# A change to a kernel

A Trainium2 kernel in raw Bass. Each change is traced through the code before it is run; then its result is given, and at the end why.

## The inputs

From the reference program:

~~~python
D_MODEL = 1024
BATCH = 1
SEQ = 512
DEPTH = 1
HEAD_DIM = 64
D_MIX = D_MODEL
D_ATTN = D_MIX // 2
D_SGU = D_MIX - D_ATTN
N_ATTN_HEADS = D_ATTN // HEAD_DIM
N_SGU_GROUPS = D_SGU // HEAD_DIM
SGU_GROUP_DIM = D_SGU // N_SGU_GROUPS
D_IN_PROJ = 3 * D_ATTN + 2 * D_SGU
DILATED_BRANCHES = ((128, 1), (512, 4), (2048, 16))
SGU_CHUNK = 128
D_FF = 4 * D_MODEL
N_REL_BUCKETS = 32
REL_MAX_DISTANCE = 1024
RMS_EPS = 1e-6
LN_EPS = 1e-5
NEG_INF = -1e30
DEPTH_2 = 2
CHUNK = 64
EPS = 1e-6
D_CONV = D_MODEL // 2
N_CONV_GROUPS = 4
CONV_WIDTH = 31
D_POOL = D_MODEL // 2
POOL_WINDOWS = (2, 4, 8, 16)
N_POOL_GROUPS = len(POOL_WINDOWS)
POOL_GROUP = D_POOL // N_POOL_GROUPS
HG_HEADS = 8
HG_DK = D_MODEL // HG_HEADS
HG_DV = HG_DK
D_HG = HG_HEADS * HG_DK
D_FF_2 = -(-8 * D_MODEL // (3 * 256)) * 256
N_EVEN = (DEPTH_2 + 1) // 2
N_ODD = DEPTH_2 // 2
_drawn_inputs = setup_inputs
def setup_inputs(seed=0):
    out = dict(first_inputs(seed))
    for name, value in second_inputs(seed + 1).items():
        if name != "x":
            out[name + "_2"] = value
    return out
def setup_inputs(seed=0):
    import zlib
    import numpy as np
    out = dict(_drawn_inputs(seed))
    spreads = {}
    factors = {'sgu_ln_b': 4.551,
     'cp_dw_b_2': 8.0,
     'cp_ln_g_2': 3.489,
     'cp_ln_b_2': 8.0,
     'cp_pool_scale_2': 2.801,
     'hg_gn_g_2': 3.664}
    for name, (base, spread) in spreads.items():
        noise = np.random.default_rng([zlib.crc32(name.encode()), seed]).standard_normal(out[name].shape)
        drawn = base * np.exp(spread * noise) if base else spread * noise
        out[name] = __import__('jax').numpy.asarray(drawn.astype(out[name].dtype))
    for name, factor in factors.items():
        out[name] = (out[name] * factor).astype(out[name].dtype)
    return out
~~~

## The kernel

This version passes the check below. Parts that the changes do not touch are left out, as marked.

~~~python
import math
from contextlib import ExitStack
import numpy as np
import concourse.bass as bass
from concourse import mybir
ALU = mybir.AluOpType
ACT = mybir.ActivationFunctionType
F32 = mybir.dt.float32
F32R = mybir.dt.float32r
I32 = mybir.dt.int32
P = 128
SEQ = 512
D = 1024
KT = D // P
TT = SEQ // P
HEAD_DIM = 64
D_ATTN = D // 2
PAIRS = D_ATTN // P
N_HEADS = D_ATTN // HEAD_DIM
# ... lines 20 to 24 left out
POOL_WINDOWS = (2, 4, 8, 16)
POOL_PAD = 16
HG_HEADS = D // P
# ... lines 28 to 35 left out
COPIES = 16
# ... lines 37 to 39 left out
AHEAD = 2
# ... lines 41 to 53 left out
VECTORS = (("g_pre_mix", 8), ("g_post_mix", 8), ("g_pre_ffn", 8), ("g_post_ffn", 8),
# ... lines 55 to 57 left out
COL = {}
for _name, _n in VECTORS:
    COL[_name] = sum(n for _, n in VECTORS[:len(COL)])
N_VEC = sum(n for _, n in VECTORS)
class Banks:
# ... lines 63 to 66 left out
    def stage(self, name, uses, repeats=1):
        n = [0] * 8
        for tag, b in uses:
            n[b] += 1
            self.first[name, tag] = (b, self.count[b] + n[b])
        for tag, b in uses:
            self.per[name, tag] = n[b]
        for b in range(8):
            self.count[b] += n[b] * repeats
    def bank(self, name, tag):
        return self.first[name, tag][0]
    def nth(self, name, tag, turn=0):
        k = self.first[name, tag][1]
        return k if isinstance(turn, int) and turn == 0 else turn * self.per[name, tag] + k
    def before(self, name, tag, turn=0):
        return self.nth(name, tag, turn) - 1
# ... lines 83 to 95 stand in the diff
    out = [(("h", h, m), 4 * h + m) for h in range(2) for m in range(4)]
    b.stage("wout", out)
# ... lines 98 to 113 left out
    b.stage("hgin", up, HG_HEADS)
    b.stage("hg", [("vt", 5), ("own", 7)] + [(("s", i), (4, 5, 7)[i % 3]) for i in range(len(LEVELS))]
# ... lines 116 to 121 left out
def build(nc, x, w, vec, sgu_w, sgu_b, rel_bias, dw_w, pool_w, ident_c, onehot_c, lnmult_c,
          poolinv_c, mask_c, diag_c, scratch, out):
    banks = bank_plan()
    nth, before = banks.nth, banks.before
    with ExitStack() as ctx:
        def sb(name, shape, dt=F32, scope=ctx):
            return scope.enter_context(nc.sbuf_tensor(name, shape, dt))
        def sem(name):
            return ctx.enter_context(nc.semaphore(name))
# ... lines 131 to 133 left out
        xT = sb("xT", [P, KT, SEQ])
        h_hi = sb("h_hi", [P, KT, SEQ], F32R)
        h_lo = sb("h_lo", [P, KT, SEQ], F32R)
        ident = sb("ident", [P, P])
        ones = sb("ones", [P, P])
        vecs = sb("vecs", [P, N_VEC])
# ... lines 140 to 142 left out
        lbt = sb("lbt", [P, 8, HG_HEADS])
        hcol = sb("hcol", [P, HG_HEADS, 4])
# ... lines 145 to 147 left out
        rs = sb("rs", [P, SEQ])
        sq = sb("sq", [P, 2, SEQ])
        ss = sb("ss", [P, SEQ])
        with ExitStack() as s:
            xin = sb("xin", [P, TT, D], scope=s)
            onehot = sb("onehot", [N_BUCKETS, 1024], scope=s)
            lnmult = sb("lnmult", [N_HEADS, 1024], scope=s)
            relrow = sb("relrow", [N_HEADS, 1024], scope=s)
# ... lines 156 to 158 left out
        with ExitStack() as s:
            btab = sb("btab", [P, N_HEADS, SKEW], scope=s)
            with ExitStack() as before_zv:
                vrows = sb("vrows", [N_VEC, P], scope=before_zv)
                trows = sb("trows", [TAPS * 4, P], scope=before_zv)
                relb = sb("relb", [N_BUCKETS, N_HEADS], scope=before_zv)
# ... lines 165 to 167 left out
                xdiag = sb("xdiag", [P, TT, P], scope=before_zv)
            k_lo = sb("k_lo", [P, 2, SEQ], F32R, scope=s)
            vT = sb("vT", [P, SEQ], scope=s)
# ... lines 171 to 182 stand in the diff
            gv = sb("gv", [P, 4, SEQ], scope=s)
            sgub = sb("sgub", [P, 4, P], scope=s)
# ... lines 185 to 235 left out
        ps = ctx.enter_context(nc.psum_tensor("ps", [P, 8, 512], F32))
        def bank(stage, tag):
            return ps[:, banks.bank(stage, tag), :]
        filled = [sem(f"filled{b}") for b in range(8)]
        drained = [sem(f"drained{b}") for b in range(8)]
        x_in = [sem(f"x_in{t}") for t in range(TT)]
# ... lines 242 to 246 left out
        xdiag_ready = sem("xdiag_ready")
        sgu_in = sem("sgu_in")
        poolw_in = sem("poolw_in")
        rel_out = sem("rel_out")
        btab_in = [sem(f"btab_in{g}") for g in range(2)]
        rel_in = sem("rel_in")
# ... lines 253 to 256 left out
        set_up = sem("set_up")
        lb_step = sem("lb_step")
        lb_exp = sem("lb_exp")
        sq_ready = sem("sq_ready")
        sq_used = sem("sq_used")
# ... lines 262 to 267 stand in the diff
        sgu_step = sem("sgu_step")
        sgu_sq = sem("sgu_sq")
# ... lines 270 to 346 left out
        def _(sp):
# ... lines 348 to 469 left out
        def _(pool):
# ... lines 471 to 525 left out
        def _(act):
            act.preload_act_table_set(LOG_TABLES)
            def split(first, j, turn=0, per=0):
# ... lines 529 to 532 left out
                act.activation(whi[:, u % RING, :, :], raw[:, u % RING, :, :], ACT.Copy).then_inc(unit_hi, 1)
            def square(i, k, tile):
                if k >= 2:
                    act.wait_ge(sq_used, KT * (i - 1) + k - 1)
                act.activation(sq[:, k % 2, :], tile, ACT.Square).then_inc(sq_ready, 1)
            def inv_rms(i):
# ... lines 539 to 543 left out
                act.activation(rs[:, :], rs[:, :], ACT.Exp, scale=-0.5).then_inc(rs_ready, 1)
            def h_parts(n, i, ready, name, off=0, units={}):
                for k in range(KT):
# ... lines 547 to 549 left out
                    c = COL[name] + off + k
                    act.activation(h_hi[:, k, :], xT[:, k, :], ACT.Copy, scale=vecs[:, c:c + 1]).then_inc(hi_ready, 1)
                    square(i, k, xT[:, k, :])
# ... lines 553 to 556 left out
            act.wait_ge(set_up, 3)
            for t in range(TT):
                act.wait_ge(x_in[t], 16)
                if t:
                    act.wait_ge(xss_ready, t)
                act.activation(xsq[:, :], xin[:, t, :], ACT.Square, accum_out=xss[:, t:t + 1]).then_inc(xss_ready, 1)
                act.wait_ge(xss_ready, t + 1)
                act.activation(xrs[:, t:t + 1], xss[:, t:t + 1], ACT.Ln, bias=eps6[:, :], scale=1.0 / D)\
# ... lines 565 to 579 stand in the diff
                act.wait_ge(filled[m], nth("zv", ("m", m)))
# ... lines 581 to 593 stand in the diff
            split(U_QKV, 1)
            act.wait_ge(filled[5], nth("zvnorm", "var"))
            act.activation(rs[:, :], bank("zvnorm", "var"), ACT.Ln, bias=eps5[:, :], scale=1.0 / (4 * P))\
                .then_inc(drained[5], 1)
            act.wait_ge(drained[5], nth("zvnorm", "var"))
            act.activation(rs[:, :], rs[:, :], ACT.Exp, scale=-0.5).then_inc(rs_ready, 1)
            split(U_QKV, 2)
            split(U_QKV, 3)
            def drain_qkv(stage, turn, p):
                for e in range(2):
                    own, other = own_rows(e), own_rows(1 - e)
                    for m, dst in ((1, k_his), (0, q_parts)):
                        act.wait_ge(filled[m], nth(stage, ("m", m), turn))
                        act.activation(dst[own, e, :], bank(stage, ("m", m))[own], ACT.Copy,
                                       scale=HEAD_DIM ** -0.5 if m == 0 else 1.0).then_inc(qk_hi, 1)
                    act.wait_ge(qk_hi, p * 6 + (3 * e + 1))
# ... lines 610 to 619 stand in the diff
            def attend(p, u_count, units, before_it, following=None):
                act.wait_ge(filled[6], nth("att", "vtok", p))
                act.activation(vtok[:, :], bank("att", "vtok"), ACT.Copy).then_inc(drained[6], 1)
# ... lines 623 to 627 left out
                for i in range(8):
                    act.wait_ge(neg_ready, p * 8 + (i + 1))
                    act.activation(prob[:, i % 2, :], sbias[:, i % 2, :], ACT.Exp, bias=nmax[:, i:i + 1],
# ... lines 631 to 633 left out
                    if i == 1:
                        act.wait_ge(sg_ready, p + 1)
                        act.activation(tile_of(m_hi, 4 + p), ug[:, :], ACT.Copy).then_inc(sg_hi, 1)
                        if before_it is not None:
                            pair_out(before_it)
                if following is not None:
                    drain_qkv("qkv", following, following + 1)
            u_first = nth("qkv0", ("m", 3))
            attend(0, u_first, lambda i: split(U_QKV + 4, i), None, 0)
            with act.Fori(0, PAIRS - 2) as r:
# ... lines 644 to 649 stand in the diff
                    act.wait_ge(drained[b], nth("ffndown", ("d", k // 4, k % 4), FFN_GROUPS - 1))
                    square(3, k, acc[:, k, :])
            def wout_squares(tiles):
                for k in tiles:
                    b = banks.bank("wout", ("h", k // 4, k % 4))
# ... lines 655 to 666 left out
            def ffn_up(j0, g, turn_of_bank, par, turn=0, per=0, begin=0, middle=None):
# ... lines 668 to 672 left out
                for m in range(4):
                    act.wait_ge(drained[banks.bank(stage, ("m", m))], nth(stage, ("m", m), turn_of_bank))
# ... lines 675 to 736 left out
            for j in range(4):
                cg, cb = COL["cp_ln_g_2"] + j, COL["cp_ln_b_2"] + j
                act.wait_ge(cln_y, j + 1)
                act.activation(csq[:, j, :], conv[:, j, :], ACT.Silu, bias=vecs[:, cb:cb + 1],
                               scale=vecs[:, cg:cg + 1]).then_inc(cs_ready, 1)
# ... lines 742 to 839 left out
            act.activation(yrs[:, :], yrs[:, :], ACT.Exp, scale=-0.5).then_inc(yrs_ready, 1)
# ... lines 841 to 846 left out
        def _(pe):
            def unit(first, j, xh, xl, kts, stage, tags, starts, stops, turn=0, per=0, order=(0, 1, 2, 3), use=None,
# ... lines 849 to 856 left out
                for a, m in tiles[part]:
                    if wait_tile and m == order[0]:
                        wait_tile(a)
                    b = banks.bank(stage, tags[m])
                    if starts and a == 0:
                        pe.wait_ge(drained[b], before(stage, tags[m], use))
                    for i, (wt, xt) in enumerate(((wlo, xh), (whi, xl), (whi, xh))):
                        last = stops and a == 1 and i == 2
                        mm = pe.matmul(ps[:, b, :], wt[:, s, a, m * P:(m + 1) * P], xt[:, kts[a], :],
                                       start=starts and a == 0 and i == 0, stop=last)
                        if not begun:
                            mm.then_inc(unit_begun, 1)
                            begun = True
                        if last:
                            mm.then_inc(filled[b], 1)
            def group(first, j0, stage, tags, turn=0, per=0, order=(0, 1, 2, 3), use=None, n=None, between=None,
                      halfway=None):
                for j in range(4):
# ... lines 875 to 881 stand in the diff
                        unit(first, j0 + j, h_hi, h_lo, (2 * j, 2 * j + 1), stage, tags, j == 0, j == 3, turn, per, order,
                             use, tile if n is not None else None, j == 3 and n is None, part)
# ... lines 884 to 887 left out
            def keep_clock(b, n):
                for _ in range(n):
                    pe.matmul(ps[:, b, 0:P], ident[:, :], ident[:, :], start=True, stop=True)
            def norm_sum(i):
                b = banks.bank(f"norm{i}", "sum")
                pe.wait_ge(drained[b], before(f"norm{i}", "sum"))
                if i in (1, 3):
                    pe.wait_ge(sq_used, KT * i - 1)
                    pe.matmul(ps[:, b, :], ones[:, :], ss[:, :], start=True, stop=False)
                    pe.wait_ge(sq_ready, KT * i)
                    pe.matmul(ps[:, b, :], ones[:, :], sq[:, (KT - 1) % 2, :], start=False, stop=True).then_inc(filled[b], 1)
                else:
# ... lines 900 to 905 stand in the diff
            for i in range(2):
# ... lines 907 to 920 stand in the diff
            pe.transpose(bank("small", "taps")[:, 0:4 * TAPS], trows[:, :], ident[0:4 * TAPS, 0:4 * TAPS])\
                .then_inc(filled[5], 1)
            for i in range(2):
                pe.wait_ge(drained[4 + i], before("small", f"ws{i}"))
# ... lines 925 to 936 stand in the diff
                    pe.wait_ge(gsum_step, 3)
                    pe.matmul(bank("zvnorm", "mean"), ones[:, :], gsum[:, :], start=True, stop=True).then_inc(filled[4], 1)
                if j == 1:
                    pe.wait_ge(drained[5], before("zvnorm", "var"))
                    pe.wait_ge(gsum_step, 6)
                    pe.matmul(bank("zvnorm", "var"), ones[:, :], gsum[:, :], start=True, stop=True).then_inc(filled[5], 1)
            group(U_QKV, 0, "qkv0", up_tags, between=sgu_sums)
            for j in range(4):
                pe.wait_ge(drained[4 + j], before("sgu", ("vt", j)))
                pe.wait_ge(sgu_y, j + 1)
# ... lines 947 to 960 stand in the diff
                b = banks.bank("att", ("s", i))
                if t == 0:
# ... lines 963 to 965 left out
                pe.wait_ge(drained[b], before("att", ("s", i), p))
                pe.matmul(ps[:, b, :], q_parts[:, e, cols], k_lo[:, e, :], start=True, stop=False)
                pe.matmul(ps[:, b, :], q_parts[:, e, cols], k_his[:, e, :], start=False, stop=True).then_inc(filled[b], 1)
            def values_turned(p):
                pe.wait_ge(drained[2], nth("qkv0", ("m", 2)) + p)
                pe.wait_ge(drained[6], before("att", "vtok", p))
                for t in range(TT):
                    mm = pe.transpose(ps[:, 6, t * P:(t + 1) * P], vT[:, t * P:(t + 1) * P], ident[:, :])
                mm.then_inc(filled[6], 1)
            def pair_out(p):
                pe.wait_ge(onorm_ready, p * 2 + 2)
                pe.wait_ge(drained[7], before("att", "oT", p))
                for t in range(TT):
                    mm = pe.transpose(ps[:, 7, t * P:(t + 1) * P], onorm[:, t, :], ident[:, :])
                mm.then_inc(filled[7], 1)
            def attend(p, units, before_it, following=None):
                def turn(i):
                    pe.wait_ge(prob_ready, p * 8 + (i + 1))
                    pe.wait_ge(drained[6], before("att", ("t", i), p))
                    for k in range(TT):
                        mm = pe.transpose(ps[:, 6, k * P:(k + 1) * P], prob[:, i % 2, k * P:(k + 1) * P], ident[:, :])
                    mm.then_inc(filled[6], 1)
                def values(i):
# ... lines 989 to 991 left out
                    if t == 0:
                        pe.wait_ge(drained[7], before("att", ("o", e), p))
                    for k in range(TT):
                        mm = pe.matmul(ps[:, 7, cols], probT[:, i % 2, k * P:(k + 1) * P],
                                       vtok[:, k * P + HEAD_DIM * e:k * P + HEAD_DIM * (e + 1)],
                                       start=k == 0, stop=k == TT - 1)
                    if t == TT - 1:
                        mm.then_inc(filled[7], 1)
# ... lines 1000 to 1041 left out
            def head_units(j0, j, part, turn=0, per=0):
                unit(U_QKV + j0, j, h_hi, h_lo, (2 * j, 2 * j + 1), "qkv", up_tags, j == 0, j == 3, turn, per,
# ... lines 1044 to 1049 left out
            def wout_early(j, part):
# ... lines 1051 to 1053 left out
                    pe.wait_ge(drained[7], nth("att", "oT", 1))
                if j < 3:
# ... lines 1056 to 1061 stand in the diff
                attend(r + 1, lambda j, part: head_units(8, j, part, r, 4), r, r + 2)
            attend(PAIRS - 1, wout_early, PAIRS - 2)
# ... lines 1064 to 1098 left out
            def pool_product(j):
                b = banks.bank("cpin", ("pool", j))
                pe.wait_ge(drained[b], before("cpin", ("pool", j)))
                pe.wait_ge(pdiff_ready, j + 1)
                pe.matmul(ps[:, b, :], poolw[:, j, :], pdiff[:, j, :], start=True, stop=True).then_inc(filled[b], 1)
            def conv_taps(lo, hi):
                for i in range(lo, hi):
                    mm = pe.matmul(bank("cpin", "conv"), tapdiag[:, i, :], apad[:, 3, i:i + SEQ],
# ... lines 1107 to 1160 left out
            def core(n, dense, before_it):
# ... lines 1162 to 1168 left out
                for t in range(TT):
                    mm = pe.transpose(ps[:, 5, t * P:(t + 1) * P], iT[:, t * P:(t + 1) * P], ident[:, :])
# ... lines 1171 to 1174 left out
                for t in range(TT):
                    mm = pe.matmul(ps[:, 7, t * P:(t + 1) * P], kk[:, t * P:(t + 1) * P], qh[:, t * P:(t + 1) * P],
                                   start=True, stop=True)
                mm.then_inc(filled[7], 1)
                for i in range(L):
# ... lines 1180 to 1186 left out
                    for t in range(TT):
                        mm = pe.matmul(ps[:, b, t * 64:(t + 1) * 64], kk[:, t * P:(t + 1) * P],
# ... lines 1189 to 1193 left out
                for t in range(3):
                    mm = pe.transpose(ps[:, 5, t * P:(t + 1) * P], kk[:, t * P:(t + 1) * P], ident[:, :])
# ... lines 1196 to 1199 left out
                for t in range(3):
                    mm = pe.matmul(ps[:, 6, t * P:(t + 1) * P], keT[:, t * P:(t + 1) * P], vh[:, t * P:(t + 1) * P], start=True, stop=True)
# ... lines 1202 to 1208 left out
                for t in range(TT):
                    cols = slice(t * P, (t + 1) * P)
                    mm = pe.matmul(ps[:, 6, cols], vh[:, t * P:(t + 1) * P], score[:, cols], start=True, stop=t == 0)
                    if t:
                        mm = pe.matmul(ps[:, 6, cols], state[:, (t - 1) * P:t * P], qd[:, cols], start=False, stop=True)
# ... lines 1214 to 1244 left out
            def out_half(h, t):
                b = banks.bank("end", ("y", t, h))
                pe.wait_ge(drained[b], before("end", ("y", t, h)))
                for k in range(4):
                    pe.wait_ge(y_ready, 4 * h + k + 1)
                    mm = pe.transpose(ps[:, b, k * P:(k + 1) * P], yT[:, 4 * h + k, t * P:(t + 1) * P], ident[:, :])
# ... lines 1251 to 1257 left out
            for t in range(TT):
                mm = pe.matmul(ps[:, 7, t:t + 1], ss[:, t * P:(t + 1) * P], ones[:, 0:1], start=True, stop=True)
# ... lines 1260 to 1262 left out
        def _(dve):
# ... lines 1264 to 1266 left out
            def col(name, k):
                return vecs[:, COL[name] + k:COL[name] + k + 1]
            def lo_part(n, k, name, off=0):
                dve.wait_ge(hi_ready, KT * n + k + 1)
# ... lines 1271 to 1273 left out
            def sum_square(i, k):
                if k:
                    dve.wait_ge(sq_ready, KT * (i - 1) + k + 1)
                if k == 1:
                    dve.tensor_tensor(ss[:, :], sq[:, 0, :], sq[:, 1, :], ALU.add).then_inc(sq_used, 2)
                elif k:
                    dve.wait_ge(sq_used, KT * (i - 1) + k)
                    dve.tensor_tensor(ss[:, :], ss[:, :], sq[:, k % 2, :], ALU.add).then_inc(sq_used, 1)
# ... lines 1282 to 1293 left out
            def post_normed(i, rs_n, gain, name):
                dve.wait_ge(rs_ready, rs_n)
                dve.sem_inc(sq_used, 1)
                for k in range(KT + 2):
                    if k < KT:
                        dve.scalar_tensor_tensor(out=acc[:, k, :], in0=acc[:, k, :], scalar=col(gain, k), in1=rs[:, :],
                                                 op0=ALU.mult, op1=ALU.mult).then_inc(post_step, 1)
                        dve.wait_ge(post_step, KT * i + k + 1)
                        dve.tensor_tensor(xT[:, k, :], xT[:, k, :], acc[:, k, :], ALU.add).then_inc(x_ready, 1)
                    if 1 <= k <= KT:
                        lo_part(i + 1, k - 1, name)
                    if k >= 2:
                        sum_square(2 * i + 2, k - 2)
# ... lines 1307 to 1327 stand in the diff
            for i in range(2):
# ... lines 1329 to 1362 stand in the diff
                    ready(m)
                    if m > 1:
                        dve.wait_ge(step, done + m - 1)
                    dve.tensor_tensor(total, tiles[:, 0, :] if m == 1 else total, tiles[:, m, :], ALU.add).then_inc(step, 1)
            sum_tiles(gsum[:, :], gv, lambda m: dve.wait_ge(drained[m], nth("zv", ("m", m))), gsum_step, 0)
            dve.wait_ge(filled[4], nth("zvnorm", "mean"))
            for m in range(4):
                dve.scalar_tensor_tensor(out=gv[:, m, :], in0=bank("zvnorm", "mean"), scalar=-1.0 / (4 * P), in1=gv[:, m, :],
                                         op0=ALU.mult, op1=ALU.add).then_inc(sgu_step, 1)
            dve.wait_ge(sgu_step, 4)
            dve.sem_inc(drained[4], 1)
            sum_tiles(gsum[:, :], sgu_vt, lambda m: dve.wait_ge(sgu_sq, m + 1), gsum_step, 3)
            dve.wait_ge(rs_ready, 1)
            for m in range(4):
                dve.tensor_tensor(gv[:, m, :], gv[:, m, :], rs[:, :], ALU.mult).then_inc(sgu_step, 1)
                dve.wait_ge(sgu_step, 5 + m)
                dve.tensor_scalar(gv[:, m, :], gv[:, m, :], col("sgu_ln_g", m), col("sgu_ln_b", m), ALU.mult, ALU.add)\
                    .then_inc(sgu_y, 1)
            def qk_low(e, p):
                own, other = own_rows(e), own_rows(1 - e)
                dve.wait_ge(qk_hi, p * 6 + 3 * e + 1)
                dve.tensor_tensor(k_lo[own, e, :], ps[own, 1, :], k_his[own, e, :].bitcast(F32), ALU.subtract)\
                    .then_inc(qk_lo, 1)
                dve.wait_ge(qk_hi, p * 6 + 3 * e + 2)
                dve.scalar_tensor_tensor(out=q_parts[other, e, :], in0=ps[own, 0, :], scalar=HEAD_DIM ** -0.5,
                                         in1=q_parts[own, e, :].bitcast(F32), op0=ALU.mult, op1=ALU.subtract)\
                    .then_inc(qk_lo, 1)
                if e:
                    dve.wait_ge(qk_lo, p * 4 + 4)
                    dve.sem_inc(drained[0], 1)
                    dve.sem_inc(drained[1], 1)
            for e in range(2):
# ... lines 1395 to 1406 stand in the diff
                dve.tensor_tensor(ug[:, :], ug[:, :], tile_of(gv, p), ALU.mult).then_inc(sg_ready, 1)
            def sgu_low(p):
# ... lines 1409 to 1416 stand in the diff
                dve.wait_ge(filled[b], nth("att", ("s", i), p))
                tab = btab[:, 2 * p + e, (3 - t) * P:(3 - t) * P + SEQ]
                dve.tensor_tensor_reduce(sbias[:, i % 2, :], ps[:, b, :], tab, 1.0, -3e38, ALU.add, ALU.max,
# ... lines 1420 to 1422 left out
            def normal(e, p):
                cols = slice(HEAD_DIM * e, HEAD_DIM * (e + 1))
                dve.wait_ge(prob_ready, p * 8 + 4 * e + 4)
                dve.reciprocal(rden[:, 4 * e:4 * e + 4], den[:, 4 * e:4 * e + 4]).then_inc(den_inv, 1)
                dve.wait_ge(den_inv, p * 2 + e + 1)
                dve.wait_ge(filled[7], nth("att", ("o", e), p))
                dve.tensor_tensor(onorm[:, :, cols], ps[:, 7, :].rearrange("p (t f) -> p t f", f=P)[:, :, cols],
                                  rden[:, 4 * e:4 * e + 4].unsqueeze(2).broadcast_to([P, TT, HEAD_DIM]), ALU.mult)\
                    .then_inc(drained[7], 1)
                dve.wait_ge(drained[7], nth("att", ("o", e), p))
                dve.sem_inc(onorm_ready, 1)
            def pair_low(p):
                dve.wait_ge(o_hi, p + 1)
                dve.tensor_tensor(m_lo[:, p, :], ps[:, 7, :], m_hi[:, p, :].bitcast(F32), ALU.subtract)\
                    .then_inc(drained[7], 1)
            def attend(p):
# ... lines 1439 to 1463 left out
                turned(7)
                if p + 1 < PAIRS:
# ... lines 1466 to 1477 stand in the diff
                dve.tensor_copy(acc[:, k, :], ps[:, b, :]).then_inc(drained[b], 1)
                if k % 4:
# ... lines 1480 to 1484 left out
            def ffn_up(g, turn_of_bank, par):
                stage = "ffn0" if isinstance(g, int) and g == 0 else "ffnup"
                def hidden(m):
                    b = banks.bank(stage, ("m", m))
                    dve.wait_ge(filled[b], nth(stage, ("m", m), turn_of_bank))
                    dve.scalar_tensor_tensor(out=relu[:, m % 2, :], in0=ps[:, b, :], scalar=0.0, in1=rs[:, :],
                                             op0=ALU.max, op1=ALU.mult).then_inc(drained[b], 1)
                def parts(m):
                    dve.wait_ge(drained[banks.bank(stage, ("m", m))], nth(stage, ("m", m), turn_of_bank))
# ... lines 1494 to 1497 left out
                    dve.tensor_tensor(m_lo[:, 4 * par + m, :], hid[:, m % 2, :], m_hi[:, 4 * par + m, :].bitcast(F32),
                                      ALU.subtract).then_inc(hid_lo, 1)
# ... lines 1500 to 1815 left out
def constants():
# ... lines 1817 to 1825 left out
    lnmult = np.where(seen > 0, np.log(np.maximum(seen, 1)), -1e30).astype(np.float32)
# ... lines 1827 to 1831 left out
    inv = np.stack([1.0 / np.minimum(np.arange(POOL_PAD) + 1, w) for w in POOL_WINDOWS]).astype(np.float32)
# ... lines 1833 to 1842 left out
def kernel(**inputs):
# ... lines 1844 to 1856 left out
    vec = take("in_vectors", np.concatenate([get[name].reshape(-1, P) for name, _ in VECTORS]))
# ... lines 1858 to 1867 left out
~~~

## The check

Each version is built for the chip and then run in the instruction-level simulator with its race detector on. The run must end, and the outputs must be finite and agree with the reference within bounds. A version can fail by a data race, a semaphore race, a deadlock, NaN or inf, wrong values, a read of memory that it has not written, or a refusal by the build. The simulator fills memory that was never written with NaN and refuses most reads of bytes that still belong to an earlier tile.

## Change 1, to the kernel above

~~~diff
--- before.py
+++ after.py
@@ -83,13 +83,13 @@
 def bank_plan():
     b = Banks()
     up = [(("m", m), m) for m in range(4)]
-    b.stage("start", [("vec", 4), ("rel0", 6), ("rel1", 7)] + [(("h", k), k) for k in range(KT)])
+    b.stage("start", [("vec", 4), ("rel0", 6), ("rel1", 7)] + [(("x", k), k) for k in range(KT)]
+            + [("rs", 4), (("tmp", 0), 5), (("tmp", 1), 6)])
     b.stage("zv", up)
     b.stage("small", [("taps", 5), ("ws0", 4), ("ws1", 5)])
-    b.stage("x", [(("x", k), 4 + k % 4) for k in range(KT)])
     b.stage("zvnorm", [("mean", 4), ("var", 5)])
     b.stage("qkv0", up)
-    b.stage("sgu", [(("vt", j), 4 + j) for j in range(4)] + [(("mix", j), 4 + j) for j in range(4)])
+    b.stage("sgu", [(("vt", j), 4 + j) for j in range(4)] + [(("mix", j), 6 + j % 2) for j in range(4)])
     b.stage("qkv", up, PAIRS - 1)
     b.stage("att", [("vtok", 6)] + [(("s", i), 4 + i % 2) for i in range(8)]
             + [(("t", i), 6) for i in range(8)] + [(("o", e), 7) for e in range(2)] + [("oT", 7)], PAIRS)
@@ -171,12 +171,11 @@
             ug = sb("ug", [P, SEQ], scope=s)
             with ExitStack() as before_pairs:
                 sgu_vt = sb("sgu_vt", [P, TT, SEQ], scope=before_pairs)
-                wsT = sb("wsT", [P, 8, P], scope=before_pairs)
-            sbias = sb("sbias", [P, 2, SEQ], scope=s)
-            prob = sbias
+            sbias = prob = sq
             probT = sb("probT", [P, 2, SEQ], scope=s)
             vtok = sb("vtok", [P, SEQ], scope=s)
             onorm = sb("onorm", [P, TT, P], scope=s)
+            wsT = sb("wsT", [P, 8, P], scope=s)
             q_parts = sb("q_parts", [P, 2, SEQ], F32R, scope=s)
             k_his = sb("k_his", [P, 2, SEQ], F32R, scope=s)
             gsum = ug
@@ -262,6 +261,8 @@
         rs_ready = sem("rs_ready")
         hi_ready = sem("hi_ready")
         lo_ready = sem("lo_ready")
+        h32_ready = sem("h32_ready")
+        h32_lo = sem("h32_lo")
         post_step = sem("post_step")
         x_ready = sem("x_ready")
         gelu_v = sem("gelu_v")
@@ -565,15 +566,24 @@
                     .then_inc(xrs_ready, 1)
                 act.wait_ge(xrs_ready, 2 * t + 1)
                 act.activation(xrs[:, t:t + 1], xrs[:, t:t + 1], ACT.Exp, scale=-0.5).then_inc(xrs_ready, 1)
-            for u in range(AHEAD):
+            def first_unit(u):
                 act.wait_ge(unit_in[u], 32)
                 act.activation(whi[:, u, :, :], raw[:, u, :, :], ACT.Copy).then_inc(unit_hi, 1)
-            act.wait_ge(drained[4], nth("start", "vec"))
-            for k in range(KT):
-                act.wait_ge(filled[k], nth("start", ("h", k)))
-                c = COL["g_pre_mix"] + k
-                act.activation(h_hi[:, k, :], bank("start", ("h", k)), ACT.Copy, scale=vecs[:, c:c + 1])\
-                    .then_inc(hi_ready, 1)
+            def x_copied(k):
+                act.wait_ge(filled[k], nth("start", ("x", k)))
+                act.activation(xT[:, k, :], bank("start", ("x", k)), ACT.Copy).then_inc(drained[k], 1)
+            def first_hi(k):
+                act.wait_ge(h32_ready, k + 1)
+                act.activation(h_hi[:, k, :], bank("start", ("tmp", k % 2)), ACT.Copy).then_inc(hi_ready, 1)
+            first_unit(0)
+            x_copied(6)
+            x_copied(2)
+            x_copied(3)
+            first_hi(0)
+            first_unit(1)
+            x_copied(7)
+            for k in range(1, KT):
+                first_hi(k)
             for j in range(4):
                 split(U_ZV, j)
             for m in range(4):
@@ -581,13 +591,6 @@
                 act.activation(gv[:, m, :], bank("zv", ("m", m)), ACT.Gelu_apprx_tanh).then_inc(drained[m], 1)
             act.preload_act_table_set(LOG_TABLES)
             split(U_QKV, 0)
-            act.wait_ge(lb_step, 3)
-            act.activation(lbt[:, 2, :], lbt[:, 1, :], ACT.Exp).then_inc(lb_exp, 1)
-            act.activation(lbt[:, 4, :], lbt[:, 3, :], ACT.Exp).then_inc(lb_exp, 1)
-            for k in range(1, KT, 2):
-                b = banks.bank("x", ("x", k))
-                act.wait_ge(filled[b], nth("x", ("x", k)))
-                act.activation(xT[:, k, :], bank("x", ("x", k)), ACT.Copy).then_inc(drained[b], 1)
             for m in range(4):
                 act.wait_ge(sgu_step, m + 1)
                 act.activation(sgu_vt[:, m, :], gv[:, m, :], ACT.Square).then_inc(sgu_sq, 1)
@@ -610,10 +613,10 @@
                     act.activation(k_his[other, e, :], k_his[own, e, :].bitcast(F32), ACT.Copy).then_inc(qk_hi, 1)
                 act.wait_ge(filled[2], nth(stage, ("m", 2), turn))
                 act.activation(vT[:, :], bank(stage, ("m", 2)), ACT.Copy).then_inc(drained[2], 1)
+            drain_qkv("qkv0", 0, 0)
             for j in range(4):
                 act.wait_ge(filled[4 + j], nth("sgu", ("vt", j)))
                 act.activation(sgu_vt[:, j, :], bank("sgu", ("vt", j)), ACT.Copy).then_inc(drained[4 + j], 1)
-            drain_qkv("qkv0", 0, 0)
             def pair_out(p):
                 act.wait_ge(filled[7], nth("att", "oT", p))
                 act.activation(tile_of(m_hi, p), bank("att", "oT"), ACT.Copy).then_inc(o_hi, 1)
@@ -644,6 +647,9 @@
                 attend(r + 1, r + (u_first + 1), lambda i: split(U_QKV + 8, i, r, 4), r, r + 1)
             attend(PAIRS - 1, u_first + PAIRS - 1, lambda i: split(U_WOUT, i) if i < 3 else None, PAIRS - 2)
             pair_out(PAIRS - 1)
+            act.wait_ge(lb_step, 3)
+            act.activation(lbt[:, 2, :], lbt[:, 1, :], ACT.Exp).then_inc(lb_exp, 1)
+            act.activation(lbt[:, 4, :], lbt[:, 3, :], ACT.Exp).then_inc(lb_exp, 1)
             def acc_squares(tiles):
                 for k in tiles:
                     b = 4 + k % 4
@@ -875,7 +881,7 @@
                     def tile(a, j=j):
                         k = 2 * j + a
                         if n == 0:
-                            pe.wait_ge(drained[k], nth("start", ("h", k)))
+                            pe.wait_ge(h32_lo, k + 1)
                         else:
                             pe.wait_ge(lo_ready, KT * (n - 1) + k + 1)
                     for part in (slice(0, 4), slice(4, 8)) if j == 3 and halfway else (slice(0, 8),):
@@ -900,6 +906,9 @@
                     pe.wait_ge(sq_used, KT * i)
                     pe.matmul(ps[:, b, :], ones[:, :], ss[:, :], start=True, stop=True).then_inc(filled[b], 1)
             up_tags = [("m", m) for m in range(4)]
+            pe.wait_ge(set_up, 1)
+            for _ in range(8):
+                pe.matmul(ps[:, 0, 0:P], ones[:, :], ones[:, :], start=True, stop=True)
             pe.wait_ge(gains_in, 16 * 2)
             pe.transpose(bank("start", "vec")[:, 0:N_VEC], vrows[:, :], ident[0:N_VEC, 0:N_VEC]).then_inc(filled[4], 1)
             pe.wait_ge(rel_in, 16 * 3)
@@ -907,14 +916,18 @@
                 pe.matmul(bank("start", f"rel{i}")[0:N_HEADS, :], relb[:, :], onehot[:, i * 512:(i + 1) * 512],
                           start=True, stop=True).then_inc(filled[6 + i], 1)
             for t in range(TT):
-                pe.wait_ge(xdiag_ready, t + 1)
-                for k in range(KT):
+                pe.wait_ge(x_in[t], 16)
+                for k in (4, 0, 5, 2, 6, 1, 3, 7):
                     if t == 0:
-                        pe.wait_ge(drained[k], before("start", ("h", k)))
-                    mm = pe.matmul(ps[:, k, t * P:(t + 1) * P], xin[:, t, k * P:(k + 1) * P], xdiag[:, t, :],
-                                   start=True, stop=True)
+                        pe.wait_ge(drained[k], before("start", ("x", k)))
+                    mm = pe.transpose(ps[:, k, t * P:(t + 1) * P], xin[:, t, k * P:(k + 1) * P], ident[:, :])
                     if t == TT - 1:
                         mm.then_inc(filled[k], 1)
+            pe.wait_ge(drained[4], before("start", "rs"))
+            for t in range(TT):
+                pe.wait_ge(xdiag_ready, t + 1)
+                mm = pe.matmul(ps[:, 4, t * P:(t + 1) * P], ones[:, :], xdiag[:, t, :], start=True, stop=True)
+            mm.then_inc(filled[4], 1)
             group(U_ZV, 0, "zv", up_tags, n=0)
             pe.wait_ge(small_in, 16 * 2)
             pe.wait_ge(drained[5], before("small", "taps"))
@@ -925,12 +938,6 @@
                 for g in range(4):
                     mm = pe.transpose(ps[:, 4 + i, g * P:(g + 1) * P], wsin[:, 4 * i + g, :], ident[:, :])
                 mm.then_inc(filled[4 + i], 1)
-            for k in range(KT):
-                b = banks.bank("x", ("x", k))
-                pe.wait_ge(drained[b], before("x", ("x", k)))
-                for t in range(TT):
-                    mm = pe.transpose(ps[:, b, t * P:(t + 1) * P], xin[:, t, k * P:(k + 1) * P], ident[:, :])
-                mm.then_inc(filled[b], 1)
             def sgu_sums(j):
                 if j == 0:
                     pe.wait_ge(drained[4], before("zvnorm", "mean"))
@@ -947,14 +954,17 @@
                 for t in range(TT):
                     mm = pe.transpose(ps[:, 4 + j, t * P:(t + 1) * P], gv[:, j, t * P:(t + 1) * P], ident[:, :])
                 mm.then_inc(filled[4 + j], 1)
-            for j in range(4):
-                pe.wait_ge(drained[4 + j], before("sgu", ("mix", j)))
-                for t in range(TT):
-                    for e in range(2):
-                        mm = pe.matmul(ps[HEAD_DIM * e:HEAD_DIM * (e + 1), 4 + j, t * P:(t + 1) * P],
-                                       sgu_vt[:, j, t * P + HEAD_DIM * e:t * P + HEAD_DIM * (e + 1)],
-                                       wsT[:, 2 * j + e, :], start=True, stop=True)
-                mm.then_inc(filled[4 + j], 1)
+            def mixes():
+                for j in range(4):
+                    b = banks.bank("sgu", ("mix", j))
+                    pe.wait_ge(drained[4 + j], nth("sgu", ("vt", j)))
+                    pe.wait_ge(drained[b], before("sgu", ("mix", j)))
+                    for t in range(TT):
+                        for e in range(2):
+                            mm = pe.matmul(ps[HEAD_DIM * e:HEAD_DIM * (e + 1), b, t * P:(t + 1) * P],
+                                           sgu_vt[:, j, t * P + HEAD_DIM * e:t * P + HEAD_DIM * (e + 1)],
+                                           wsT[:, 2 * j + e, :], start=True, stop=True)
+                    mm.then_inc(filled[b], 1)
             def scores(i, p):
                 e, t = i // 4, i % 4
                 cols = slice(t * P, (t + 1) * P)
@@ -1056,6 +1066,7 @@
                     out_unit(U_WOUT, "wout", j, part)
             scores(0, 0)
             scores(1, 0)
+            mixes()
             values_turned(0)
             attend(0, lambda j, part: head_units(4, j, part), None, 1)
             with pe.Fori(0, PAIRS - 2) as r:
@@ -1307,21 +1318,51 @@
             dve.wait_ge(gains_in, 16 * 2)
             dve.wait_ge(filled[4], nth("start", "vec"))
             dve.tensor_copy(vecs[:, :], bank("start", "vec")[:, 0:N_VEC]).then_inc(drained[4], 1)
-            for t in range(TT):
+            def token_scales(t):
                 dve.wait_ge(xrs_ready, 2 * t + 2)
                 dve.tensor_scalar(xdiag[:, t, :], ident[:, :], xrs[:, t:t + 1], None, ALU.mult).then_inc(xdiag_ready, 1)
-                if t == 0:
-                    dve.wait_ge(rel_in, 16 * 3)
-                    for i in range(2):
-                        dve.wait_ge(filled[6 + i], nth("start", f"rel{i}"))
-                        dve.tensor_tensor(relrow[:, i * 512:(i + 1) * 512], bank("start", f"rel{i}")[0:N_HEADS, :],
-                                          lnmult[:, i * 512:(i + 1) * 512], ALU.add).then_inc(drained[6 + i], 1)
+            def x_copied(k):
+                dve.wait_ge(filled[k], nth("start", ("x", k)))
+                dve.tensor_copy(xT[:, k, :], bank("start", ("x", k))).then_inc(drained[k], 1)
+            token_scales(0)
+            dve.wait_ge(rel_in, 16 * 3)
+            for i in range(2):
+                dve.wait_ge(filled[6 + i], nth("start", f"rel{i}"))
+                dve.tensor_tensor(relrow[:, i * 512:(i + 1) * 512], bank("start", f"rel{i}")[0:N_HEADS, :],
+                                  lnmult[:, i * 512:(i + 1) * 512], ALU.add).then_inc(drained[6 + i], 1)
+            token_scales(1)
+            token_scales(2)
+            x_copied(4)
+            x_copied(0)
+            token_scales(3)
+            x_copied(5)
+            x_copied(1)
+            def scaled(k):
+                b = banks.bank("start", ("tmp", k % 2))
+                dve.wait_ge(drained[k], nth("start", ("x", k)))
+                if k < 2:
+                    dve.wait_ge(drained[b], before("start", ("tmp", k)))
+                else:
+                    dve.wait_ge(h32_lo, k - 1)
+                dve.scalar_tensor_tensor(out=ps[:, b, :], in0=xT[:, k, :], scalar=col("g_pre_mix", k),
+                                         in1=bank("start", "rs"), op0=ALU.mult, op1=ALU.mult).then_inc(h32_ready, 1)
+            def first_lo(k):
+                dve.wait_ge(hi_ready, k + 1)
+                dve.tensor_tensor(h_lo[:, k, :], bank("start", ("tmp", k % 2)), h_hi[:, k, :].bitcast(F32), ALU.subtract)\
+                    .then_inc(h32_lo, 1)
             dve.wait_ge(drained[4], nth("start", "vec"))
+            dve.wait_ge(filled[4], nth("start", "rs"))
+            scaled(0)
             for k in range(KT):
-                dve.wait_ge(hi_ready, k + 1)
-                dve.scalar_tensor_tensor(out=h_lo[:, k, :], in0=bank("start", ("h", k)), scalar=col("g_pre_mix", k),
-                                         in1=h_hi[:, k, :].bitcast(F32), op0=ALU.mult, op1=ALU.subtract)\
-                    .then_inc(drained[k], 1)
+                if k + 1 < KT:
+                    scaled(k + 1)
+                first_lo(k)
+            dve.wait_ge(h32_ready, KT)
+            dve.sem_inc(drained[4], 1)
+            dve.wait_ge(h32_lo, KT)
+            for b in (5, 6):
+                dve.sem_inc(filled[b], 1)
+                dve.sem_inc(drained[b], 1)
             dve.wait_ge(filled[5], nth("small", "taps"))
             dve.tensor_copy(taps[:, :, :], bank("small", "taps")[:, 0:4 * TAPS].rearrange("p (t j) -> p t j", j=4))\
                 .then_inc(drained[5], 1)
@@ -1329,34 +1370,6 @@
                 dve.wait_ge(filled[4 + i], nth("small", f"ws{i}"))
                 dve.tensor_copy(wsT[:, 4 * i:4 * i + 4, :], bank("small", f"ws{i}").rearrange("p (g t) -> p g t", t=P))\
                     .then_inc(drained[4 + i], 1)
-            logits = [vecs[:, COL["hg_lb_logits_2"] + i * HG_HEADS:COL["hg_lb_logits_2"] + (i + 1) * HG_HEADS]
-                      for i in range(2)]
-            top, less, ex, tot, inv, p0, p1, lb = (lbt[:, i, :] for i in range(8))
-            less1, ex1 = tot, inv
-            dve.tensor_tensor(top, logits[0], logits[1], ALU.max).then_inc(lb_step, 1)
-            dve.wait_ge(lb_step, 1)
-            dve.tensor_tensor(less, logits[0], top, ALU.subtract).then_inc(lb_step, 1)
-            dve.tensor_tensor(less1, logits[1], top, ALU.subtract).then_inc(lb_step, 1)
-            dve.wait_ge(lb_exp, 2)
-            dve.tensor_tensor(tot, ex, ex1, ALU.add).then_inc(lb_step, 1)
-            dve.wait_ge(lb_step, 4)
-            dve.reciprocal(top, tot).then_inc(lb_step, 1)
-            dve.wait_ge(lb_step, 5)
-            dve.tensor_tensor(p0, ex, top, ALU.mult).then_inc(lb_step, 1)
-            dve.tensor_tensor(p1, ex1, top, ALU.mult).then_inc(lb_step, 1)
-            dve.wait_ge(lb_step, 7)
-            dve.tensor_tensor(lb, p0, p1, ALU.add).then_inc(lb_step, 1)
-            dve.wait_ge(lb_step, 8)
-            dve.tensor_tensor(hcol[:, :, 1], lb, p0, ALU.subtract).then_inc(lb_step, 1)
-            dve.wait_ge(lb_step, 9)
-            dve.tensor_scalar(hcol[:, :, 0], hcol[:, :, 1], -1.0, 1.0, ALU.mult, ALU.add).then_inc(lb_step, 1)
-            dve.tensor_scalar(hcol[:, :, 2], hcol[:, :, 1], -1.0, None, ALU.add).then_inc(lb_step, 1)
-            dve.tensor_copy(hcol[:, :, 3], vecs[:, COL["hg_gn_g_2"]:COL["hg_gn_g_2"] + HG_HEADS]).then_inc(lb_step, 1)
-            dve.wait_ge(lb_step, 12)
-            for k in range(0, KT, 2):
-                b = banks.bank("x", ("x", k))
-                dve.wait_ge(filled[b], nth("x", ("x", k)))
-                dve.tensor_copy(xT[:, k, :], bank("x", ("x", k))).then_inc(drained[b], 1)
             def sum_tiles(total, tiles, ready, step, done):
                 ready(0)
                 for m in range(1, 4):
@@ -1395,12 +1408,12 @@
                 dve.memset(k_lo[own_rows(1 - e), e, :].bitcast(F32), 0.0).then_inc(k_zero, 1)
             qk_low(0, 0)
             qk_low(1, 0)
-            dve.wait_ge(sgu_in, 32)
-            for j in range(4):
-                dve.wait_ge(filled[4 + j], nth("sgu", ("mix", j)))
+            def mixed(j):
+                b = banks.bank("sgu", ("mix", j))
+                dve.wait_ge(filled[b], nth("sgu", ("mix", j)))
                 dve.tensor_tensor(gv[:, j, :].rearrange("p (t s) -> p t s", s=P),
                                   bank("sgu", ("mix", j)).rearrange("p (t s) -> p t s", s=P),
-                                  sgub[:, j, :].unsqueeze(1).broadcast_to([P, TT, P]), ALU.add).then_inc(drained[4 + j], 1)
+                                  sgub[:, j, :].unsqueeze(1).broadcast_to([P, TT, P]), ALU.add).then_inc(drained[b], 1)
             def sgu_out(p):
                 u_count = nth("qkv0", ("m", 3)) + p
                 dve.wait_ge(drained[3], u_count)
@@ -1409,8 +1422,6 @@
                 dve.wait_ge(sg_hi, p + 1)
                 dve.tensor_tensor(tile_of(m_lo, 4 + p), ug[:, :], tile_of(m_hi, 4 + p).bitcast(F32), ALU.subtract)\
                     .then_inc(sg_lo, 1)
-            dve.wait_ge(drained[7], nth("sgu", ("mix", 3)))
-            dve.wait_ge(btab_in[0], 16 * (P // COPIES))
             def biased(i, p):
                 e, t = i // 4, i % 4
                 b = banks.bank("att", ("s", i))
@@ -1466,12 +1477,42 @@
                     qk_low(1, p + 1)
                     biased(1, p + 1)
                 normal(1, p)
+            dve.wait_ge(btab_in[0], 16 * (P // COPIES))
             biased(0, 0)
+            dve.wait_ge(sgu_in, 32)
+            mixed(0)
             biased(1, 0)
+            for j in range(1, 4):
+                mixed(j)
+            dve.wait_ge(drained[7], nth("sgu", ("mix", 3)))
             dve.wait_ge(btab_in[1], 16 * (P // COPIES))
             for p in range(PAIRS):
                 attend(p)
             pair_low(PAIRS - 1)
+            logits = [vecs[:, COL["hg_lb_logits_2"] + i * HG_HEADS:COL["hg_lb_logits_2"] + (i + 1) * HG_HEADS]
+                      for i in range(2)]
+            top, less, ex, tot, inv, p0, p1, lb = (lbt[:, i, :] for i in range(8))
+            less1, ex1 = tot, inv
+            dve.tensor_tensor(top, logits[0], logits[1], ALU.max).then_inc(lb_step, 1)
+            dve.wait_ge(lb_step, 1)
+            dve.tensor_tensor(less, logits[0], top, ALU.subtract).then_inc(lb_step, 1)
+            dve.tensor_tensor(less1, logits[1], top, ALU.subtract).then_inc(lb_step, 1)
+            dve.wait_ge(lb_exp, 2)
+            dve.tensor_tensor(tot, ex, ex1, ALU.add).then_inc(lb_step, 1)
+            dve.wait_ge(lb_step, 4)
+            dve.reciprocal(top, tot).then_inc(lb_step, 1)
+            dve.wait_ge(lb_step, 5)
+            dve.tensor_tensor(p0, ex, top, ALU.mult).then_inc(lb_step, 1)
+            dve.tensor_tensor(p1, ex1, top, ALU.mult).then_inc(lb_step, 1)
+            dve.wait_ge(lb_step, 7)
+            dve.tensor_tensor(lb, p0, p1, ALU.add).then_inc(lb_step, 1)
+            dve.wait_ge(lb_step, 8)
+            dve.tensor_tensor(hcol[:, :, 1], lb, p0, ALU.subtract).then_inc(lb_step, 1)
+            dve.wait_ge(lb_step, 9)
+            dve.tensor_scalar(hcol[:, :, 0], hcol[:, :, 1], -1.0, 1.0, ALU.mult, ALU.add).then_inc(lb_step, 1)
+            dve.tensor_scalar(hcol[:, :, 2], hcol[:, :, 1], -1.0, None, ALU.add).then_inc(lb_step, 1)
+            dve.tensor_copy(hcol[:, :, 3], vecs[:, COL["hg_gn_g_2"]:COL["hg_gn_g_2"] + HG_HEADS]).then_inc(lb_step, 1)
+            dve.wait_ge(lb_step, 12)
             for k in range(KT):
                 b = banks.bank("wout", ("h", k // 4, k % 4))
                 dve.wait_ge(filled[b], nth("wout", ("h", k // 4, k % 4)))
~~~

### Trace

1. The diff, in order.
- `bank_plan`: "start" becomes vec 4, rel0 6, rel1 7, x k in bank k, rs 4, tmp0 5, tmp1 6. Stage "x" goes. The mixes move to banks 6 and 7.
- SBUF: `sbias = prob = sq`, and `wsT` moves behind `onorm`.
- Semaphores `h32_ready` and `h32_lo` are new.
- ACT: `first_unit`, `x_copied`, `first_hi`. The lb exps move behind the last `pair_out`, and `drain_qkv` moves before the vt copies.
- PE: eight warm matmuls in bank 0, transposes of raw `xin`, a broadcast of the scales into bank 4, a new zv wait, and `mixes()` after two scores.
- DVE: `token_scales`, `x_copied`, `scaled`, `first_lo`, hand increments. The lb block and the mixed adds move.

2. Bank ordinals after "start". Bank 4: vec 1, x4 2, rs 3. Bank 5: x5 1, tmp0 2. Bank 6: rel0 1, x6 2, tmp1 3. Bank 7: rel1 1, x7 2. Banks 0-3: 1 each. PE increments filled[4] three times, and DVE gives drained[4] vec, x4 and the `sem_inc`. Banks 5 and 6 receive one `filled` and one `drained` by hand, reaching 2/2 and 3/3. The counts agree.

3. Can the hand increments race with PE's? The next PE fill of bank 5 is taps, which waits drained[5] >= 2. DVE issues that increment after the filled one. Bank 6 is next filled by vt2, which waits drained[6] >= 3. DVE first waits `h32_lo` 8, so both tmp banks have been read. Drained[4] rises only after `h32_ready` 8, so rs has no reader left. Closed.

4. The first normalisation. PE waits `x_in[t]`, then transposes; `ident` is covered by `gains_in` 32. Bank 4 waits drained >= 1, and banks 6 and 7 wait the relrow adds. The rs matmul computes `ones`^T @ xdiag[:, t, :], which puts each token's scale on every partition. It waits drained[4] >= 2 and `xdiag_ready` 1 to 4. The value x * gain * rs equals the old product.

5. Progress here. ACT finishes all xrs steps without PE. DVE issues token 0, rel adds, tokens 1 and 2, x4, x0, token 3, x5, x1. PE needs token 3 only after all x transposes, and x4 and x0 depend on PE transposes alone. ACT copies 6, 2, 3 and then waits `h32_ready` 1. scaled(0) needs drained[0] 1, drained[5] 1 and filled[4] 3, all available. scaled(1) needs drained[6] 2, from ACT's first copy. scaled(7) needs drained[7] 2; ACT does x7 before first_hi(1). No cycle.

6. Reuse of tmp banks. scaled(2) writes bank 5 after `h32_lo` >= 1; first_lo(0) had waited `hi_ready` 1, so ACT's read is over too. scaled(5) writes bank 6 after `h32_lo` 4, meaning first_lo(3). scaled(7) waits 6, meaning first_lo(5). ACT reads tmp k while DVE writes the other tmp bank. The DVE operand set is xT in SBUF, one PSUM input (bank 4), a [P,1] scalar and an fp32 PSUM output. The Trainium skill's PSUM page allows one PSUM tensor input and 4-byte writes, so both are legal.

7. Readers of the parts. The zv tiles wait `h32_lo` k+1, which carries `hi_ready` k+1. Zv banks 0-3 wait drained >= 1, the x copies. `xT` tiles copied by ACT reach DVE through `scaled`'s waits. ACT loses its wait on vec, yet `h32_ready` follows DVE's drained[4] wait, so later reads of `vecs` are ordered.

8. SBUF layout. Old: sgu_vt 8 KiB plus wsT 4 KiB, overlaid by sbias 4, probT 4, vtok 2, onorm 2. New: sgu_vt 8 KiB overlaid by probT 4, vtok 2, onorm 2, then wsT 4. The total is 12 KiB both ways and `q_parts` stays put. wsT is now shared with nobody in this block.

9. Do probT, vtok or onorm overwrite sgu_vt before the late mixes read it? `mixes()` precedes `values_turned(0)` on PE. ACT writes vtok only after that stage's filled[6]; the tensor-engine page says matmuls complete in program order. probT and onorm come from still later fills. Closed.

10. The sq alias. DVE's first sbias write comes after btab_in and filled[4], while norm squares start after attention. `square` has no wait for k < 2, so could it overwrite prob? ACT reaches it only after `pair_out(3)`, whose filled[7] follows the last prob transposes on PE. Closed.

11. The sgu ordinals. After small and zvnorm: bank 4 at 5, 5 at 5, 6 at 3, 7 at 2. vt0 6, vt1 6, vt2 4, vt3 3; mix0 5, mix1 4, mix2 6, mix3 5; s0 and s1 7; vtok 7. scores(0,0) waits drained[4] 6 and scores(1,0) waits drained[5] 6, the ACT copies. mix0 waits 6 and 4, mix1 waits 6 and 3, mix2 waits drained[6] 5 from mixed(0), mix3 waits drained[7] 4 from mixed(1).

12. Deadlock between biased and mixes? DVE: biased(0), mixed(0), biased(1), mixed(1..3). PE: scores 0 and 1, then mixes 0..3. biased(1) needs only scores(1), already issued. `values_turned` waits drained[6] 6, from mixed(2). ACT's early `drain_qkv` needs qkv0 fills, which precede the vt transposes. No cycle.

13. Same-engine reads of `gv`. `sgu_out` follows DVE's wait on drained[7] 5, incremented by mixed(3), the last of the four adds on a strict FIFO engine. Closed. The wsT copies reach PE by drained[4] >= 4 and drained[5] >= 4 in `sgu_sums`.

14. The lb block. DVE runs it after `pair_low(3)`, which waits `o_hi`; ACT gives that in `pair_out(3)` and then waits `lb_step` 3. DVE waits `lb_exp` 2. They meet. Counts still reach 12. tot overwrites less1 only after both exps.

15. Warm matmuls. They read `ones` after `set_up` 1; which setup write increments first is in left-out lines. The bank 0 output is overwritten by the same engine's x transposes. xin's last PE read is now earlier.

16. Weighing. No printed line shows a fault. The riskiest new access is `mixes()` reading sgu_vt beneath vtok, closed by PE order before `values_turned(0)`; next is tmp reuse, closed by `h32_lo` k-1. What remains is the left-out order of `set_up`. The forecast is a pass.

Verdict before the run: it passes the check (chance of passing: 83 in 100).

### Result

The version passed the check. It also gave the right result on a Trainium2 chip.

## Why change 1 passed

A near version failed with a data race:

~~~text
RaceCondition: Single-core race (core 0)
READ(sgu_vt) without proper synchronization with prior op WRITE(sbias) which is DVE instruction #58, but this READ is only synchronized with DVE instructions through #55.
Prior Instruction I-7769 : DVE TENSOR_TENSOR_REDUCE_ADD_MAX wait:S[filled4]>=7 out=[dt.float32@sbias_set:[[1024, 128], [1, 512]], dt.float32@amax_set:[[8, 128], [1, 1]]] in=[dt.float32@ps_set+2048:[[4096, 128], [1, 512]], dt.float32@btab_set+384:[[7168, 128], [1, 512]], -300000000000000000000000000000000000000, 1] isa_opcode=174 verify=True op_name=TENSOR_TENSOR_REDUCE_ADD_MAX rd1_en=True subdim=0 shape=CustomDveShape.TTSS imm2=0.0 row=1 perf_max=0 stateful=False 
[cut]
~~~

From that version to this one:

~~~diff
--- before.py
+++ after.py
@@ -172,10 +172,9 @@
             with ExitStack() as before_pairs:
                 sgu_vt = sb("sgu_vt", [P, TT, SEQ], scope=before_pairs)
-                wsT = sb("wsT", [P, 8, P], scope=before_pairs)
-            sbias = sb("sbias", [P, 2, SEQ], scope=s)
-            prob = sbias
+            sbias = prob = sq
             probT = sb("probT", [P, 2, SEQ], scope=s)
             vtok = sb("vtok", [P, SEQ], scope=s)
             onorm = sb("onorm", [P, TT, P], scope=s)
+            wsT = sb("wsT", [P, 8, P], scope=s)
             q_parts = sb("q_parts", [P, 2, SEQ], F32R, scope=s)
             k_his = sb("k_his", [P, 2, SEQ], F32R, scope=s)
~~~

The change moves `mixes()`, which reads `sgu_vt`, behind `scores(0, 0)` and `scores(1, 0)`. It also lets DVE run `biased(0, 0)` before any `mixed`. In the kernel before the change, `sbias` lay over the first 4 KiB of the 8 KiB `sgu_vt`. What protected it there included DVE's waits on the `filled` counts of all four mixes, in the loop of adds, and the `dve.wait_ge(drained[7], nth("sgu", ("mix", 3)))` behind them, all issued before the first `biased`. Now `biased(0, 0)` stands ahead of every one of them.

`sbias = prob = sq` keeps the new order right, because `biased` now writes outside `sgu_vt`. The tensors of this block now over `sgu_vt` are `probT` 4 KiB, `vtok` 2 KiB and `onorm` 2 KiB. ACT writes `vtok` only after the fill that PE issues behind `mixes()`, and the other two are written later still.

The near version still opened `sbias` right after `before_pairs` closed. Its message pairs WRITE(sbias), a DVE instruction waiting `S[filled4]>=7`, with READ(sgu_vt). Count 7 of bank 4 is `("s", 0)`, so the write is `biased(0, 0)`. The reading instruction is cut off, but at this point the only printed code that still reads `sgu_vt` is the matmuls of `mixes()`. The deciding rule comes from the message and the scopes in the code: when one engine writes and another reads the same bytes, even under two names, the pair needs an ordering wait. The `sbias` and `prob` lines of the near diff bear on this; `wsT` keeps its offset of 8 KiB.

The trace in hindsight. The forecast was right. Steps 8 and 9 decided it: the new overlay of `sgu_vt` holds, in this block, only `probT`, `vtok` and `onorm`, all written after the mixes. Step 10 closed the new sharing with `sq`. The counts of step 11 recompute, and the message confirms s0 at 7. Step 12 lists `biased(0)` ahead of `mixed(0)`, but only to look for a deadlock. The trace never drew from that order that removing `sbias` from the overlay was essential; the removal appears only as a layout fact. Step 15 rested on left-out lines for `set_up`, and step 10 on left-out PE lines around the last pair. The simulator pass settles those doubts for its race detector. The chip run shows a right result there, not the absence of every race.

To carry over. When a consumer of a scoped buffer is moved later and a wait is moved behind other writers, list every tensor that reuses that buffer's bytes and check that each one's first write still follows the moved read.
